# A change to a kernel

A Trainium2 kernel in Tile for eight cores. Each change is traced through the code before it is run; then its result is given, and at the end why.

## The inputs

From the reference program:

~~~python
D_MODEL = 4096
BATCH = 1
SEQ = 256
DEPTH = 1
CTX_LEN = 256
GRID_W = 64
MIX_WIDTH = D_MODEL
RET_WIDTH = MIX_WIDTH // 2
CONV_WIDTH = MIX_WIDTH - RET_WIDTH
RET_HEADS = 8
RET_HEAD_DIM = RET_WIDTH // RET_HEADS
RET_CHUNK = 128
CONV_KERNEL = 31
ROPE_BASE = 10000.0
NORM_EPS = 1e-6
IN_COLS = 4 * RET_WIDTH + 3 * CONV_WIDTH
kernel_name = "hymba_retention_conformer_dit_block"
_drawn_inputs = setup_float32
def setup_float32(seed: int = 0) -> dict:
    key = jax.random.key(0)
    ks = jax.random.split(key, 18)
    f32 = jnp.float32
    nrm = lambda k, s: jax.random.normal(k, s, f32)
    base_decay = jnp.log1p(-(2.0 ** (-5.0 - jnp.arange(RET_HEADS, dtype=f32))))
    return {
        "x": nrm(ks[0], (BATCH, SEQ, D_MODEL)),
        "c": nrm(ks[1], (BATCH, D_MODEL)),
        "ctx": nrm(ks[2], (BATCH, CTX_LEN, D_MODEL)),
        "c_ctx": nrm(ks[3], (D_MODEL,)),
        "ada_w": nrm(ks[4], (DEPTH, D_MODEL, 3 * D_MODEL)) * (0.5 * D_MODEL ** -0.5),
        "ada_b": 0.01 * nrm(ks[5], (DEPTH, 3 * D_MODEL)),
        "pre_norm_g": 1.0 + 0.05 * nrm(ks[6], (DEPTH, D_MODEL)),
        "post_norm_g": 1.0 + 0.05 * nrm(ks[7], (DEPTH, D_MODEL)),
        "w_in": nrm(ks[8], (DEPTH, D_MODEL, IN_COLS)) * (D_MODEL ** -0.5),
        "ret_log_decay_fwd": base_decay[None, :] * (1.0 + 0.1 * nrm(ks[9], (DEPTH, RET_HEADS))),
        "ret_log_decay_bwd": base_decay[None, :] * (1.0 + 0.1 * nrm(ks[10], (DEPTH, RET_HEADS))),
        "ret_gn_g": 1.0 + 0.05 * nrm(ks[11], (DEPTH, RET_WIDTH)),
        "conv_dw_w": nrm(ks[12], (DEPTH, CONV_KERNEL, CONV_WIDTH)) * (CONV_KERNEL ** -0.5),
        "conv_dw_b": 0.01 * nrm(ks[13], (DEPTH, CONV_WIDTH)),
        "conv_ln_g": 1.0 + 0.05 * nrm(ks[14], (DEPTH, CONV_WIDTH)),
        "conv_ln_b": 0.01 * nrm(ks[15], (DEPTH, CONV_WIDTH)),
        "w_out": nrm(ks[16], (DEPTH, MIX_WIDTH, D_MODEL)) * (MIX_WIDTH ** -0.5),
    }
def setup_float32(seed=0):
    import zlib
    import numpy as np
    out = dict(_drawn_inputs(seed))
    spreads = {}
    factors = {'ada_b': 4.012,
     'post_norm_g': 3.779,
     'ret_gn_g': 4.552,
     'conv_dw_b': 8.0,
     'conv_ln_g': 6.079,
     'conv_ln_b': 61.407}
    for name, (base, spread) in spreads.items():
        noise = np.random.default_rng([zlib.crc32(name.encode()), seed]).standard_normal(out[name].shape)
        drawn = base * np.exp(spread * noise) if base else spread * noise
        out[name] = __import__('jax').numpy.asarray(drawn.astype(out[name].dtype))
    for name, factor in factors.items():
        out[name] = (out[name] * factor).astype(out[name].dtype)
    return out
def setup_inputs():
    return {k: jnp.asarray(v).astype(jnp.bfloat16) for k, v in setup_float32(0).items()}
~~~

## The kernel

This version passes the check below.

~~~python
import math
import ml_dtypes
import numpy as np
from concourse import bass, mybir
from concourse.libnrt import PhysicalAddress, get_dma_mask_from_physical, logical_to_physical_core_id
F32 = mybir.dt.float32
BF16 = mybir.dt.bfloat16
Alu = mybir.AluOpType
Act = mybir.ActivationFunctionType
EPS = 1e-6
GROUPS = [list(range(8))]
S8 = ("core_a", "core_b", "hbm")
C_PERM, C_COS, C_SIN = 0, 128, 640
C_N = 1152
C0_ID, C0_SELV, C0_SEL4 = 0, 128, 130
C0_N = 134
def input_shard_spec():
    return {
        "ret_log_decay_fwd": (None, S8),
        "ret_log_decay_bwd": (None, S8),
        "ret_gn_g": (None, S8),
        "conv_dw_w": (None, None, S8),
        "conv_dw_b": (None, S8),
        "conv_ln_g": (None, S8),
        "conv_ln_b": (None, S8),
        "c": (None, S8),
        "c_ctx": (S8,),
        "ada_w": (None, S8, None),
        "w_out": (None, None, S8),
        "post_norm_g": (None, S8),
    }
def _const_tables():
    z = np.zeros((128, C0_N), np.float32)
    z[:, C0_ID:C0_ID + 128] = np.eye(128)
    z[0:32, C0_SELV] = 1.0
    z[32:64, C0_SELV + 1] = 1.0
    for R in range(8):
        for g in range(2):
            z[2 * R + g, C0_SEL4 + g] = 1.0
    t = np.zeros((128, C_N), np.float32)
    for c in range(128):
        t[(c + 64) % 128, C_PERM + c] = 1.0
    tok = np.arange(256, dtype=np.float32)
    pos = [np.floor(tok / 64), tok % 64]
    inv = (10000.0 ** (-np.arange(64, dtype=np.float32) / 64)).astype(np.float32)
    for h in range(2):
        ang = inv[:, None] * pos[h][None, :]
        cs, sn = np.cos(ang), np.sin(ang)
        t[:, C_COS + 256 * h:C_COS + 256 * (h + 1)] = np.concatenate([cs, cs], 0)
        t[:, C_SIN + 256 * h:C_SIN + 256 * (h + 1)] = np.concatenate([-sn, sn], 0)
    return z.astype(ml_dtypes.bfloat16), t.astype(ml_dtypes.bfloat16)
def kernel(tc, ins, outs):
    from contextlib import ExitStack
    with ExitStack() as es:
        _body(tc, ins, outs, es)
def _body(tc, ins, outs, es):
    nc = tc.nc
    ve, ac, pe, gp, sy = nc.vector, nc.scalar, nc.tensor, nc.gpsimd, nc.sync
    out = outs[0]
    x = ins["x"][0].rearrange("(t p) (c r n) -> t p c r n", p=128, c=4, r=8)
    ctx = ins["ctx"][0].rearrange("(t p) (c r n) -> t p c r n", p=128, c=4, r=8)
    ada_w = ins["ada_w"][0].rearrange("(kt p) n -> p kt n", p=128)
    ada_b = ins["ada_b"][0]
    w_in = ins["w_in"][0].rearrange("(kt p) n -> p kt n", p=128)
    w_out = ins["w_out"][0].rearrange("(kt p) n -> p kt n", p=128)
    crow = ins["c"][0].rearrange("(r f) -> r f", f=128)
    ccrow = ins["c_ctx"].rearrange("(r f) -> r f", f=128)
    c0t, c1t = _const_tables()
    c0_d = nc.inline_tensor(c0t, name="consts_a")
    c1_d = nc.inline_tensor(c1t, name="consts_b")
    P = lambda name, bufs=1: es.enter_context(tc.tile_pool(name=name, bufs=bufs))
    pp = P("persist")
    blkp = P("blkp", 19)
    hp = P("hp", 4)
    ep = P("ep", 2)
    tmp = P("tmp", 2)
    latep = P("latep", 4)
    psA = es.enter_context(tc.psum_pool(name="psA", bufs=5))
    psB = es.enter_context(tc.psum_pool(name="psB", bufs=3))
    def T(shape, dt, name):
        return pp.tile(shape, dt, name=name)
    def L(shape, dt, name):
        return latep.tile(shape, dt, name=name, tag="l2k")
    def psb(shape, dt, name):
        return psB.tile(shape, dt, name=name, tag="psB")
    cst0 = T([128, C0_N], BF16, "cst0")
    ac.dma_start(cst0[:], c0_d[:, :])
    v2 = T([8, 128], BF16, "v2")
    vb = T([12, 128], BF16, "vb")
    ac.dma_start(v2[0:4, :], crow)
    ac.dma_start(v2[4:8, :], ccrow)
    DEPTH = 4
    issued, gates = [], []
    def after(ld, ins):
        tc.add_manual_dep(ld.ins, ins.ins.name,
                          mybir.DependencyInfo(mybir.DependencyClass.Sync, mybir.DependencyReason.DATA))
    def bulk(ld):
        if len(issued) >= DEPTH:
            after(ld, issued[-DEPTH])
        for g in gates:
            after(ld, g)
        gates.clear()
        issued.append(ld)
    def blk(view, eng=sy):
        t = blkp.tile([128, 2048], BF16, name="blk", tag="blk")
        a = view.shape[1]
        v = t[:].rearrange("p (a b) -> p a b", a=a)
        for i in range(2):
            s = slice(i * a // 2, (i + 1) * a // 2)
            bulk(eng.dma_start(v[:, s], view[:, s]))
        return v
    def load_ada(c, t, h, eng=sy):
        base = 4096 * t + 1024 * c + 512 * h
        return blk(ada_w[:, :, base:base + 512], eng)
    def load_w(j, kb):
        W[j, kb] = blk(w_in[:, 8 * kb:8 * kb + 8, bass.ds(pid[0] * 256 + 2048 * j, 256)])
    W, ada, pid = {}, {}, []
    xs = T([128, 4, 512], BF16, "xs")
    def load_x(src, g0):
        for t in range(2):
            ld = sy.dma_start(xs[:, g0 + t, :].rearrange("p (c r n) -> p c r n", c=4, r=1), src[t][:, :, bass.ds(pid[0], 1), :])
            if g0 and gates:
                after(ld, gates[0])
    ada[0] = {}
    for h in range(2):
        ada[0][0, h] = load_ada(0, 0, h)
        if h == 0:
            pid.append(sy.partition_id())
            load_x(x, 0)
    brow = ada_b.rearrange("(t c r f) -> t c r f", t=3, c=4, r=8)
    for t in range(2):
        sy.dma_start(vb[4 * t:4 + 4 * t, :].rearrange("c (r f) -> c r f", r=1), brow[t][:, bass.ds(pid[0], 1), :])
    sy.dma_start(vb[8:12, :].rearrange("c (r f) -> c r f", r=1),
                 ins["pre_norm_g"][0].rearrange("(c r f) -> c r f", c=4, r=8)[:, bass.ds(pid[0], 1), :])
    for h in range(2):
        ada[0][1, h] = load_ada(0, 1, h)
    ORD0 = (4, 1, 2, 5, 6, 3, 0)
    ORD = (1, 2, 4, 5, 6, 3, 0)
    load_w(4, 0)
    load_w(1, 0)
    cst = T([128, C_N], BF16, "cst")
    v3 = T([35, 256], BF16, "v3")
    lgr = T([1, 2], BF16, "lgr")
    gbp = T([1, 1024], BF16, "gbp")
    xo = T([128, 2, 512], BF16, "xo")
    ident = cst0[:, C0_ID:C0_ID + 128]
    selv = cst0[:, C0_SELV:C0_SELV + 2]
    perm = cst[:, C_PERM:C_PERM + 128]
    cosT = cst[:, C_COS:C_COS + 512]
    sinT = cst[:, C_SIN:C_SIN + 512]
    H = [hp.tile([128, 8, 512], BF16, name="H", tag="h") for _ in range(4)]
    G = [T([64, 256], BF16, f"G{c}") for c in range(4)]
    sG2 = [T([16, 128], F32, f"sG2{v}") for v in range(2)]
    cc_cm = tc.collective(replica_groups=GROUPS, sems=14,
                          shared_outs=[g[:] for g in sG2] + [g[:] for g in G] + [h[:] for h in H])
    cc = cc_cm.__enter__()
    s_h = [cc.sems[0:2], cc.sems[11:13], cc.sems[2:4], (cc.sems[4], cc.sems[13])]
    s_ss = cc.sems[5:7]
    s_a = cc.sems[7:11]
    ms = tc.manual_schedule(engines={mybir.EngineType.PE})
    ms.__enter__()
    ms2 = tc.manual_schedule(engines={mybir.EngineType.DVE, mybir.EngineType.Activation})
    ms2.__enter__()
    pv = psb([128, 8], BF16, "pv")
    pe.transpose(pv[:], v2[:], ident[0:8, 0:8])
    csM = T([128, 4, 32], BF16, "csM")
    ve.memset(csM[:], 0.0)
    ac.activation(csM[:, :, 0:2], pv[:].rearrange("p (v k) -> p k v", v=2), Act.Silu)
    bT = T([128, 12], F32, "bT")
    def bias_t():
        pvb = psb([128, 12], BF16, "pvb")
        pe.transpose(pvb[:], vb[:], ident[0:12, 0:12])
        ve.tensor_copy(bT[:], pvb[:])
        ve.tensor_scalar_add(bT[:, 4:8], bT[:, 4:8], 1.0)
    cf = T([128, C0_N], F32, "cf")
    ve.tensor_copy(cf[:], cst0[:])
    identf = cf[:, C0_ID:C0_ID + 128]
    mhalf = T([128, 2], F32, "mhalf")
    ve.memset(mhalf[:], -0.5)
    epst = T([128, 1], F32, "epst")
    ve.memset(epst[:], EPS)
    ones = T([128, 128], BF16, "ones")
    ve.memset(ones[:], 1.0)
    onesf = T([128, 128], F32, "onesf")
    ve.memset(onesf[:], 1.0)
    def stats(v):
        ss = tmp.tile([128, 2], F32, name="ss", tag="ss")
        for g in range(2):
            junk = tmp.tile([128, 512], BF16, name="junk", tag="qb")
            ac.activation(junk[:], xs[:, 2 * v + g, :], Act.Square, accum_out=ss[:, g:g + 1])
        pst2 = psb([2, 128], F32, "pst2")
        pe.matmul(pst2[:], lhsT=ss[:], rhs=identf, start=True, stop=True)
        sr2 = tmp.tile([2, 128], F32, name="sr2", tag="sr2")
        ac.copy(sr2[:], pst2[:])
        inc = cc.remote_dma_broadcast_einops(sG2[v][:], sr2[:], remote_sem=s_ss[v], repeat="R p f -> S (R p) f")
        cc.wait_inc(s_ss[v], inc, acquire=[sG2[v][:]])
    stats(0)
    warm = T([128, 1], F32, "warm")
    ac.activation(warm[:], epst[:], Act.Sqrt)
    last_e = [None]
    def ada_mm(c):
        E = ep.tile([128, 8, 2, 128], BF16, name="E", tag="E")
        for t, h in ((0, 0), (0, 1), (1, 0), (1, 1)):
            ps = psb([128, 4, 128], F32, "psada")
            for k in range(4):
                pe.matmul(ps[32 * k:32 * k + 32, :, :], lhsT=csM[:, k, :], rhs=ada[c][t, h][:, k, :],
                          start=True, stop=True, tile_position=(0, 32 * k))
            ve.tensor_copy(E[:, 4 * h:4 * h + 2, t, :], ps[:, 0:2, :])
            last_e[0] = ac.copy(E[:, 4 * h + 2:4 * h + 4, t, :], ps[:, 2:4, :])
        inc = 0
        Ev = E[:].rearrange("p s t q -> p s (t q)")
        for v in range(2):
            inc += cc.remote_dma_broadcast_einops(G[c][32 * v:32 * v + 32, :], Ev[v::32], remote_sem=s_a[c],
                                                  rearrange="R j S f -> S (R j) f")
        cc.wait_inc(s_a[c], inc, acquire=[G[c][:]])
    xT = T([128, 4, 512], BF16, "xT")
    def x_norm(v):
        p4 = psb([128, 2], F32, "p4")
        pe.matmul(p4[:], lhsT=sG2[v][:], rhs=cf[0:16, C0_SEL4:C0_SEL4 + 2], start=True, stop=True)
        rs4 = tmp.tile([128, 2], F32, name="rs4", tag="rs4")
        ac.activation(rs4[:], p4[:], Act.Sqrt, bias=epst[:], scale=1.0 / 4096)
        ve.reciprocal(rs4[:], rs4[:])
        for g in range(2):
            ve.tensor_scalar_mul(xs[:, 2 * v + g, :], xs[:, 2 * v + g, :], rs4[:, g:g + 1])
    def x_transpose(v):
        ps = psb([128, 4, 256], BF16, "pstr")
        for c in range(4):
            for g in range(2):
                pe.transpose(ps[:, c, 128 * g:128 * g + 128], xs[:, 2 * v + g, 128 * c:128 * c + 128], ident)
        ve.tensor_copy(xT[:, 0, 256 * v:256 * v + 256], ps[:, 0, :])
        ac.copy(xT[:, 1:4, 256 * v:256 * v + 256], ps[:, 1:4, :])
    def fold(c):
        ps = psb([128, 2, 2], F32, "psfold")
        for t in range(2):
            pe.matmul(ps[:, t, :], lhsT=G[c][:, 128 * t:128 * t + 128], rhs=selv[0:64, :], start=True, stop=True)
        AS = T([128, 2, 2], F32, f"AS{c}")
        ve.tensor_scalar(AS[:, 1, :], ps[:, 1, :], bT[:, 4 + c:5 + c], bT[:, 8 + c:9 + c], Alu.add, Alu.mult)
        ve.tensor_scalar_add(AS[:, 0, :], ps[:, 0, :], bT[:, c:c + 1])
        hl = tmp.tile([128, 512], BF16, name="hl", tag="hl")
        def mod(v):
            s = slice(256 * v, 256 * v + 256)
            return ve.tensor_scalar(hl[:, s], xT[:, c, s], AS[:, 1, v:v + 1], AS[:, 0, v:v + 1], Alu.mult, Alu.add)
        def send(v):
            sm = s_h[c][v]
            s = slice(256 * v, 256 * v + 256)
            inc = cc.remote_dma_broadcast_einops(H[c][:, :, s], hl[:, s], remote_sem=sm, repeat="R p f -> S p R f")
            cc.wait_inc(sm, inc, acquire=[H[c][:, :, s]])
        if c:
            mod(0)
            send(0)
            mod(1)
            send(1)
        return mod, send
    acc = {g: T([128, 512], F32, f"acc{g}") for g in (0, 1, 2, 3, 4, 5, 6, "kc", "vc")}
    def proj(g, kb):
        j = {"kc": 1, "vc": 2}.get(g, g)
        c0 = 256 if g in ("kc", "vc") else 0
        ps = psA.tile([128, 512], F32, name="psp", tag="psA")
        wt, ht = W[j, kb], H[kb]
        for h in range(2):
            o = ps[:, 256 * h:256 * h + 256]
            for k in range(8):
                if j == 2:
                    pe.matmul(o, lhsT=ht[:, k, c0 + 128 * h:c0 + 128 * h + 128], rhs=wt[:, k, :], start=k == 0, stop=k == 7)
                else:
                    pe.matmul(o, lhsT=wt[:, k, 128 * h:128 * h + 128], rhs=ht[:, k, c0:c0 + 256], start=k == 0, stop=k == 7)
        return ps
    GORD0 = (4, 1, 2, 5, "kc", "vc", 6, 3, 0)
    GORD = (1, 2, "kc", "vc", 4, 5, 6, 3, 0)
    ada_mm(0)
    bias_t()
    gates.append(last_e[0])
    load_x(ctx, 2)
    x_norm(0)
    x_transpose(0)
    mod, send = fold(0)
    gates.append(mod(0))
    for j in ORD0[2:4]:
        load_w(j, 0)
    send(0)
    def tables_a():
        pv3 = psb([128, 2, 36], BF16, "pv3")
        for b in range(2):
            pe.transpose(pv3[:, b, 0:35], v3[:, 128 * b:128 * (b + 1)], ident[0:35, 0:35])
        ve.tensor_copy(v3T[:], pv3[:, :, 0:35])
        ve.tensor_scalar_mul(wch[:], v3T[:, :, 0:31], 0.5)
        plg = psb([128, 2], F32, "plg")
        pe.matmul(plg[:], lhsT=ones[0:1, :], rhs=lgr[:], start=True, stop=True)
        ve.tensor_copy(lgf[:], plg[:])
    v3T = T([128, 2, 35], F32, "v3T")
    wch = T([128, 2, 31], BF16, "wch")
    lgf = T([128, 2], F32, "lgf")
    mask = T([128, 4, 256], F32, "mask")
    ln16 = T([128, 1], F32, "ln16")
    bfb = T([128, 2], F32, "bfb")
    nlgb = T([128, 1], F32, "nlgb")
    D = T([128, 256], F32, "D")
    ve.memset(ln16[:], -math.log(16.0))
    gp.iota(D[:], [[1, 256]], base=0, channel_multiplier=-1, allow_small_or_imprecise_dtypes=True)
    def tables_mask(jt):
        if jt == 0:
            ve.tensor_scalar(bfb[:], lgf[:], 256.0, -math.log(16.0), Alu.mult, Alu.add)
            ve.tensor_scalar_mul(nlgb[:], lgf[:, 1:2], -1.0)
        tt_ = lambda n: tmp.tile([128, 256], F32, name=n, tag="t1k")
        d, p1 = tt_("d"), tt_("p1")
        ve.tensor_scalar_add(d[:], D[:], -128.0 * jt)
        ve.tensor_scalar_max(p1[:], d[:], 0.0)
        ac.activation(mask[:, jt], p1[:], Act.Exp, bias=ln16[:], scale=lgf[:, 0:1])
        p2, e2 = tt_("p2"), tt_("e2")
        ve.tensor_scalar(p2[:], d[:], -1.0, 0.0, Alu.mult, Alu.max)
        ac.activation(e2[:], p2[:], Act.Exp, bias=ln16[:], scale=lgf[:, 1:2])
        ve.tensor_tensor(mask[:, jt], mask[:, jt], e2[:], Alu.add)
        ne, dd = tt_("ne"), tt_("dd")
        ve.tensor_scalar(ne[:], D[:], 128.0 * jt, 1.0 / 16.0, Alu.not_equal, Alu.mult)
        ve.tensor_tensor(mask[:, jt], mask[:, jt], ne[:], Alu.subtract)
        ve.tensor_scalar_add(dd[:], D[:], -128.0 * jt)
        ac.activation(mask[:, 2 + jt], dd[:], Act.Exp, bias=bfb[:, 0:1], scale=lgf[:, 0:1])
        e3 = tt_("e3")
        ac.activation(e3[:], dd[:], Act.Exp, bias=bfb[:, 1:2], scale=nlgb[:])
        ve.tensor_tensor(mask[:, 2 + jt], mask[:, 2 + jt], e3[:], Alu.add)
    dg = T([128, 2, 31, 128], BF16, "dg")
    def build_dg(b, i):
        s = slice(8 * i, min(31, 8 * i + 8))
        n = s.stop - s.start
        ve.tensor_tensor(dg[:, b, s], wch[:, b, s].unsqueeze(2).to_broadcast([128, n, 128]),
                         ident.unsqueeze(1).to_broadcast([128, n, 128]), Alu.mult)
    def store(g, kb, ps):
        if kb == 0:
            ac.copy(acc[g][:], ps[:])
        else:
            ve.tensor_tensor(acc[g][:], ps[:], acc[g][:], Alu.add)
    for kb in range(3):
        for i, g in enumerate(GORD if kb else GORD0):
            if i == 0:
                ada[kb + 1] = {}
                for t, h in ((0, 0), (0, 1), (1, 0), (1, 1)):
                    ada[kb + 1][t, h] = load_ada(kb + 1, t, h)
                for j in (ORD[2:] if kb else ORD0[4:]):
                    load_w(j, kb)
                if kb == 1:
                    sy.dma_start(v3[0:31, :], ins["conv_dw_w"][0])
                    sy.dma_start(v3[31:32, :], ins["conv_dw_b"][:, :])
                    sy.dma_start(v3[32:33, :], ins["conv_ln_g"][:, :])
                    sy.dma_start(v3[33:34, :], ins["conv_ln_b"][:, :])
                    sy.dma_start(v3[34:35, :], ins["ret_gn_g"][:, :])
                    sy.dma_start(lgr[:, 0:1], ins["ret_log_decay_fwd"][:, :])
                    sy.dma_start(lgr[:, 1:2], ins["ret_log_decay_bwd"][:, :])
                    sy.dma_start(gbp[:, 512:1024], ins["post_norm_g"][:, :])
                for j in (ORD[:2] if kb < 2 else (4, 5)):
                    load_w(j, kb + 1)
            store(g, kb, proj(g, kb))
            if kb == 0 and i == 0:
                stats(1)
            if kb == 0 and i == 1:
                x_norm(1)
            if kb == 0 and i == 2:
                x_transpose(1)
                mod(1)
                send(1)
            if i == (3 if kb else 4):
                ada_mm(kb + 1)
            if i == (5 if kb else 6):
                fold(kb + 1)
            if kb == 1 and i == 6:
                tables_a()
            if kb == 2 and i in (6, 7):
                tables_mask(i - 6)
            if kb == 1 and i > 6:
                build_dg(0, i - 7)
            if kb == 2 and (i < 3 or i > 5):
                n = i + 2 if i < 3 else i - 1
                build_dg(n // 4, n % 4)
    ms2.__exit__(None, None, None)
    for j in (6, 3, 0, 1, 2):
        load_w(j, 3)
    after(sy.dma_start(cst[:], c1_d[:, :]), issued[-1])
    wo = {}
    def load_wo(b):
        wo[b] = blk(w_out[:, 4 * b:4 * b + 4, :])
    cc_cm.__exit__(None, None, None)
    stG = L([8, 512], F32, "stG")
    Gg = T([32, 512], BF16, "Gg")
    Mc = hp.tile([128, 8, 512], BF16, name="Mc", tag="h")
    Mr = hp.tile([128, 8, 2, 256], BF16, name="Mr", tag="h")
    cc_cm = tc.collective(replica_groups=GROUPS, sems=5, shared_outs=[stG[:], Gg[:], Mc[:], Mr[:]])
    cc = cc_cm.__enter__()
    def fin(g):
        return proj(g, 3)
    psa = fin(4)
    ve.tensor_tensor(acc[4][:], psa[:], acc[4][:], Alu.add)
    psb_ = fin(5)
    ve.tensor_tensor(acc[5][:], psb_[:], acc[5][:], Alu.add)
    ac.activation(acc[5][:], acc[5][:], Act.Tanh, scale=0.5)
    up = T([128, 2, 288], BF16, "up")
    ve.memset(up[:, :, 0:16], 0.0)
    ve.memset(up[:, :, 270:288], 0.0)
    for b in (1, 0):
        s = slice(256 * b, 256 * b + 256)
        ve.scalar_tensor_tensor(up[:, b, 15:271], acc[5][:, s], 1.0, acc[4][:, s], Alu.add, Alu.mult)
    for b in range(4, 6):
        load_wo(b)
    gblk = {}
    def load_gate(b):
        gblk[b] = blk(ada_w[:, :, 8192 + 512 * b:8192 + 512 * b + 512])
    ps6 = fin(6)
    ve.tensor_tensor(acc[6][:], ps6[:], acc[6][:], Alu.add)
    sgc = acc[6]
    ac.activation(sgc[:], acc[6][:], Act.Silu)
    pc = psA.tile([128, 512], F32, name="pc", tag="psA")
    yc = L([128, 2, 512], BF16, "yc")
    for b in range(2):
        s = slice(256 * b, 256 * b + 256)
        for t in range(31):
            pe.matmul(pc[:, s], lhsT=dg[:, b, t, :], rhs=up[:, b, t:t + 256], start=t == 0, stop=t == 30)
        ac.activation(yc[:, 0, s], pc[:, s], Act.Identity, bias=v3T[:, b, 31:32])
        ac.activation(yc[:, 1, s], pc[:, s], Act.Square, bias=v3T[:, b, 31:32])
    ps3 = fin(3)
    ve.tensor_tensor(acc[3][:], ps3[:], acc[3][:], Alu.add)
    sgr = acc[3]
    ac.activation(sgr[:], acc[3][:], Act.Silu)
    kT = T([128, 2, 512], BF16, "kT")
    vv = T([128, 2, 512], BF16, "vv")
    qT = T([128, 2, 256], BF16, "qT")
    def rope_a(ps, a):
        qb = tmp.tile([128, 512], BF16, name="qb", tag="qr")
        ve.tensor_tensor(qb[:], ps[:], a[:], Alu.add)
        return qb
    def rope_b(qb, dst):
        pr = psA.tile([128, 512], F32, name="pr", tag="psA")
        for h in range(2):
            pe.matmul(pr[:, 256 * h:256 * h + 256], lhsT=perm, rhs=qb[:, 256 * h:256 * h + 256], start=True, stop=True)
        t1 = tmp.tile([128, 512], BF16, name="t1", tag="qb")
        ve.tensor_tensor(t1[:], qb[:], cosT, Alu.mult)
        t2 = tmp.tile([128, 512], BF16, name="t2", tag="qb")
        ve.tensor_tensor(t2[:], pr[:], sinT, Alu.mult)
        ve.tensor_tensor(dst, t1[:].rearrange("p (h t) -> p h t", h=2), t2[:].rearrange("p (h t) -> p h t", h=2), Alu.add)
    Eg = [ep.tile([128, 8, 256], BF16, name="Eg", tag="E") for _ in range(2)]
    def gate_mm(b):
        psg = psb([128, 512], F32, "psg")
        for k in range(4):
            pe.matmul(psg[32 * k:32 * k + 32, :], lhsT=csM[:, k, :], rhs=gblk[b][:, k, :],
                      start=True, stop=True, tile_position=(0, 32 * k))
        for i in range(2):
            ac.copy(Eg[i][:, b, :], psg[:, 256 * i:256 * i + 256])
    pst = psb([1, 512], F32, "pst")
    for w in range(2):
        for b in range(2):
            pe.matmul(pst[:, 256 * w:256 * w + 256], lhsT=ones[:, 0:1], rhs=yc[:, w, 256 * b:256 * b + 256], start=b == 0, stop=b == 1)
    st1 = L([1, 512], F32, "st1")
    ac.copy(st1[:], pst[:])
    inc = cc.remote_dma_broadcast_einops(stG[:], st1[:], remote_sem=cc.sems[0], repeat="R p f -> S (R p) f")
    cc.wait_inc(cc.sems[0], inc, acquire=[stG[:]])
    for b in range(6, 8):
        load_wo(b)
    for b in range(8):
        load_gate(b)
    after(sy.dma_start(gbp[:, 0:512], ada_b[bass.ds(pid[0] * 512 + 8192, 512)].unsqueeze(0)), issued[-1])
    after(sy.dma_start(xo[:], ins["x"][0].rearrange("(t p) n -> p t n", p=128)[:, :, bass.ds(pid[0] * 512, 512)]), issued[-1])
    qq = rope_a(fin(0), acc[0])
    gate_mm(0)
    gate_mm(1)
    qk = rope_a(fin(1), acc[1])
    rope_b(qq, qT[:])
    gate_mm(2)
    gate_mm(3)
    def meanvar(p, n, name):
        mv = T([128, 2, 2], F32, name + "mv")
        ve.tensor_scalar_mul(mv[:], p[:], 1.0 / n)
        var = T([128, 2], F32, name + "var")
        ve.tensor_tensor(var[:], mv[:, 0, :], mv[:, 0, :], Alu.mult)
        ve.tensor_tensor(var[:], mv[:, 1, :], var[:], Alu.subtract)
        ve.tensor_scalar(var[:], var[:], 0.0, EPS, Alu.max, Alu.add)
        gp.tensor_tensor(mv[:, 1, :], var[:], mhalf[:], Alu.pow)
        ve.tensor_tensor(mv[:, 0, :], mv[:, 0, :], mv[:, 1, :], Alu.mult)
        dia = L([128, 2, 2, 128], F32, name + "dia")
        rep = psb([128, 2, 256], F32, name + "rep")
        mv_gn[0] = mv
        return dia, rep
    mv_gn = [None]
    def replicate(dia, rep, mv, tt):
        for w in range(2):
            ve.tensor_scalar_mul(dia[:, tt, w, :], identf, mv[:, 1 - w, tt:tt + 1])
        pe.matmul(rep[:, :, 128 * tt:128 * tt + 128], lhsT=onesf[:], rhs=dia[:, tt], start=True, stop=True)
    bc2 = lambda t, w: t[:, w, :].unsqueeze(1).to_broadcast([128, 2, 256])
    h2 = lambda t: t[:].rearrange("p (h t) -> p h t", h=2)
    pstc = psb([128, 2, 2], F32, "pstc")
    for w in range(2):
        for tt in range(2):
            pe.matmul(pstc[:, w, tt:tt + 1], lhsT=stG[:, 256 * w + 128 * tt:256 * w + 128 * tt + 128], rhs=onesf[0:8, 0:1], start=True, stop=True)
    dia, rep = meanvar(pstc, 2048.0, "ln")
    ps = fin("kc")
    ve.tensor_tensor(kT[:, :, 256:512], ps[:].rearrange("p (h t) -> p h t", h=2),
                     acc["kc"][:].rearrange("p (h t) -> p h t", h=2), Alu.add)
    rope_b(qk, kT[:, :, 0:256])
    for tt in range(2):
        replicate(dia, rep, mv_gn[0], tt)
    z = acc[4][:].rearrange("p (h t) -> p h t", h=2)
    ve.tensor_tensor(z, h2(yc[:, 0]), bc2(rep, 0), Alu.mult)
    ve.tensor_tensor(z, z, bc2(rep, 1), Alu.subtract)
    for b in range(2):
        ac.activation(z[:, b], z[:, b], Act.Silu, bias=v3T[:, b, 33:34], scale=v3T[:, b, 32:33])
    mixc = T([128, 512], BF16, "mixc")
    ve.tensor_tensor(h2(mixc), z, h2(sgc), Alu.mult)
    def gather_mix(M, m, sm):
        inc = cc.remote_dma_broadcast_einops(M[:], m[:], remote_sem=sm, repeat="R p f -> S p R f")
        cc.wait_inc(sm, inc, acquire=[M[:]])
    gather_mix(Mc, mixc, cc.sems[1])
    gate_mm(4)
    gate_mm(5)
    ps = fin(2)
    ve.tensor_tensor(vv[:, 0], ps[:], acc[2][:], Alu.add)
    gate_mm(6)
    gate_mm(7)
    PT = L([128, 4, 256], BF16, "PT")
    for jh in range(2):
        ps = psA.tile([128, 512], F32, name="pss", tag="psA")
        for j2 in range(2):
            jt = 2 * jh + j2
            for h in range(2):
                pe.matmul(ps[:, 256 * j2:256 * j2 + 256], lhsT=kT[:, h, 128 * jt:128 * jt + 128], rhs=qT[:, h, :],
                          start=h == 0, stop=h == 1)
        ve.tensor_tensor(PT[:, 2 * jh:2 * jh + 2, :], ps[:].rearrange("p (j t) -> p j t", j=2), mask[:, 2 * jh:2 * jh + 2, :], Alu.mult)
    inc = 0
    for i in range(2):
        inc += cc.remote_dma_broadcast_einops(Gg[:, 256 * i:256 * i + 256], Eg[i][0::32], remote_sem=cc.sems[3],
                                              rearrange="R j S f -> S (R j) f")
    cc.wait_inc(cc.sems[3], inc, acquire=[Gg[:]])
    ps = fin("vc")
    ve.tensor_tensor(vv[:, 1], ps[:], acc["vc"][:], Alu.add)
    for b in range(0, 4):
        load_wo(b)
    pr = psA.tile([128, 512], F32, name="pret", tag="psA")
    for e in range(2):
        for jt in range(4):
            src = vv[:, jt // 2, 256 * (jt % 2) + 128 * e:256 * (jt % 2) + 128 * e + 128]
            pe.matmul(pr[:, 256 * e:256 * e + 256], lhsT=src, rhs=PT[:, jt, :], start=jt == 0, stop=jt == 3)
    rt = L([128, 2, 512], BF16, "rt")
    ve.tensor_copy(rt[:, 0], pr[:])
    ac.activation(rt[:, 1], pr[:], Act.Square)
    pstg = psb([128, 2, 2], F32, "pstg")
    for w in range(2):
        for tt in range(2):
            for e in range(2):
                pe.matmul(pstg[:, w, tt:tt + 1], lhsT=rt[:, w, 256 * e + 128 * tt:256 * e + 128 * tt + 128], rhs=ones[:, 0:1],
                          start=e == 0, stop=e == 1)
    dia, rep2 = meanvar(pstg, 256.0, "gn")
    z2 = acc[5][:].rearrange("p (h t) -> p h t", h=2)
    mixr = T([128, 2, 2, 128], BF16, "mixr")
    def ret_out(tt):
        ts = slice(128 * tt, 128 * tt + 128)
        replicate(dia, rep2, mv_gn[0], tt)
        bct = lambda w: rep2[:, w, ts].unsqueeze(1).to_broadcast([128, 2, 128])
        ve.tensor_tensor(z2[:, :, ts], h2(rt[:, 0])[:, :, ts], bct(0), Alu.mult)
        ve.tensor_tensor(z2[:, :, ts], z2[:, :, ts], bct(1), Alu.subtract)
        for b in range(2):
            ve.scalar_tensor_tensor(mixr[:, tt, b, :], z2[:, b, ts], v3T[:, b, 34:35], sgr[:, 256 * b + 128 * tt:256 * b + 128 * tt + 128],
                                    Alu.mult, Alu.mult)
        sm = cc.sems[2 if tt == 0 else 4]
        inc = cc.remote_dma_broadcast_einops(Mr[:, :, tt, :], mixr[:, tt].rearrange("p b t -> p (b t)"), remote_sem=sm, repeat="R p f -> S p R f")
        cc.wait_inc(sm, inc, acquire=[Mr[:, :, tt, :]])
    py = [psA.tile([128, 512], F32, name="py", tag="psA") for _ in range(2)]
    def oproj(half, tt, rs=range(8)):
        for R in rs:
            for b in range(2):
                i = 2 * R + b
                w = wo[(4 if half == 0 else 0) + i // 4]
                pe.matmul(py[tt][:], lhsT=Mc[:, R, 256 * b + 128 * tt:256 * b + 128 * tt + 128] if half == 0 else Mr[:, R, tt, 128 * b:128 * b + 128], rhs=w[:, i % 4, :],
                          start=half == 0 and i == 0, stop=half == 1 and i == 15)
    oproj(0, 0)
    ret_out(0)
    oproj(0, 1, range(4))
    ret_out(1)
    oproj(0, 1, range(4, 8))
    cc_cm.__exit__(None, None, None)
    F = [hp.tile([128, 8, 512], BF16, name="F", tag="h") for _ in range(2)]
    sG = [T([8, 128], F32, f"sG{tt}") for tt in range(2)]
    for f in F:
        ve.memset(f[:], 0.0)
    cc_cm = tc.collective(replica_groups=GROUPS, sems=4, shared_outs=[f[:] for f in F] + [s[:] for s in sG])
    cc = cc_cm.__enter__()
    psg2 = psb([128, 512], F32, "psg2")
    pe.matmul(psg2[:], lhsT=ones[0:32, :], rhs=Gg[:], start=True, stop=False)
    pe.matmul(psg2[:], lhsT=ones[0:1, :], rhs=gbp[:, 0:512], start=False, stop=True)
    pgp = psb([128, 512], F32, "pgp")
    pe.matmul(pgp[:], lhsT=ones[0:1, :], rhs=gbp[:, 512:1024], start=True, stop=True)
    pgs = acc[2]
    ac.copy(pgs[:], pgp[:])
    gpr = acc["kc"]
    ve.tensor_tensor(gpr[:], psg2[:], pgs[:], Alu.mult)
    on8c = T([8, 1], F32, "on8c")
    ve.memset(on8c[:], 1.0)
    ssy, pt, rr, fo, sr = {}, {}, {}, {}, {}
    def row_stats(tt):
        sq = tmp.tile([128, 512], BF16, name="sq", tag="qb")
        ssy[tt] = T([128, 1], F32, f"ssy{tt}")
        ac.activation(sq[:], py[tt][:], Act.Square, accum_out=ssy[tt][:])
        ve.tensor_tensor(acc[tt][:], py[tt][:], gpr[:], Alu.mult)
    def row_send(tt):
        pt = psb([1, 128], F32, "pt")
        pe.matmul(pt[:], lhsT=ssy[tt][:], rhs=identf, start=True, stop=True)
        sr = T([1, 128], F32, f"sr{tt}")
        ac.copy(sr[:], pt[:])
        inc = cc.remote_dma_broadcast_einops(sG[tt][:], sr[:], remote_sem=cc.sems[2 * tt], repeat="R p f -> S (R p) f")
        cc.wait_inc(cc.sems[2 * tt], inc, acquire=[sG[tt][:]])
    def row_rs(tt):
        pt2 = psb([128, 1], F32, "pt2")
        pe.matmul(pt2[:], lhsT=sG[tt][:], rhs=on8c[:], start=True, stop=True)
        rr = T([128, 1], F32, f"rr{tt}")
        ac.activation(rr[:], pt2[:], Act.Sqrt, bias=epst[:], scale=1.0 / 4096)
        ve.reciprocal(rr[:], rr[:])
        fo[tt] = T([128, 512], BF16, f"fo{tt}")
        ve.scalar_tensor_tensor(fo[tt][:], acc[tt][:], rr[:], xo[:, tt], Alu.mult, Alu.add)
    def send_home(tt):
        sm = cc.sems[2 * tt + 1]
        for arm in tc.SwitchCoreId([mybir.EngineType.Pool], n=512):
            me = arm.logical % 8
            phys = [logical_to_physical_core_id(arm.logical - me + r, arm.node_id_4, trn_type="TRN2") for r in range(8)]
            masks = [get_dma_mask_from_physical(p, phys[0]) for p in phys]
            home = PhysicalAddress.from_phys(phys[0])
            cc.remote_dma(F[tt][:, me, :], fo[tt][:], remote_sem=sm, pid=home.pnc, routing_id=home.rid, dma_engine_mask=masks[me])
            if me == 0:
                cc.wait_inc(sm, sum(bin(m).count("1") for m in masks), acquire=[F[tt][:]])
    def store_out(tt):
        sy.dma_start(out[0, 128 * tt:128 * tt + 128, :], F[tt][:].rearrange("p r f -> p (r f)"))
    oproj(1, 0)
    row_stats(0)
    oproj(1, 1, range(0, 2))
    row_send(0)
    oproj(1, 1, range(2, 7))
    row_rs(0)
    oproj(1, 1, range(7, 8))
    row_stats(1)
    row_send(1)
    send_home(0)
    store_out(0)
    row_rs(1)
    send_home(1)
    store_out(1)
    cc_cm.__exit__(None, None, None)
    ms.__exit__(None, None, None)
~~~

## The check

Each version is built for the chip and then run in the instruction-level simulator with its race detector on. The run must end, and the outputs must be finite and agree with the reference within bounds. A version can fail by a data race, a semaphore race, a deadlock, NaN or inf, wrong values, a read of memory that it has not written, or a refusal by the build. The simulator fills memory that was never written with NaN and refuses most reads of bytes that still belong to an earlier tile. Tile gives a tile its slot at its first write; tiles of one tag take their slots in the order in which the code first writes them, while other ready work may be reordered; a deadlock over slots is found when the kernel is built.

## Change 1, to the kernel above

~~~diff
--- before.py
+++ after.py
@@ -329,6 +329,7 @@
             ac.copy(acc[g][:], ps[:])
         else:
             ve.tensor_tensor(acc[g][:], ps[:], acc[g][:], Alu.add)
+    stats(1)
     for kb in range(3):
         for i, g in enumerate(GORD if kb else GORD0):
             if i == 0:
@@ -350,26 +351,24 @@
                     load_w(j, kb + 1)
             store(g, kb, proj(g, kb))
             if kb == 0 and i == 0:
-                stats(1)
+                x_norm(1)
             if kb == 0 and i == 1:
-                x_norm(1)
-            if kb == 0 and i == 2:
                 x_transpose(1)
                 mod(1)
                 send(1)
-            if i == (3 if kb else 4):
+            if i == 3:
                 ada_mm(kb + 1)
-            if i == (5 if kb else 6):
+            if i == 5:
                 fold(kb + 1)
-            if kb == 1 and i == 6:
+            if kb == 0 and i == 6:
                 tables_a()
-            if kb == 2 and i in (6, 7):
-                tables_mask(i - 6)
-            if kb == 1 and i > 6:
+            if kb == 0 and i > 6:
                 build_dg(0, i - 7)
-            if kb == 2 and (i < 3 or i > 5):
-                n = i + 2 if i < 3 else i - 1
+            if kb == 1 and i in (0, 1, 4, 6, 7, 8):
+                n = (0, 1, 4, 6, 7, 8).index(i) + 2
                 build_dg(n // 4, n % 4)
+            if kb == 2 and i in (0, 1):
+                tables_mask(i)
     ms2.__exit__(None, None, None)
     for j in (6, 3, 0, 1, 2):
         load_w(j, 3)
@@ -492,6 +491,10 @@
     ve.tensor_tensor(kT[:, :, 256:512], ps[:].rearrange("p (h t) -> p h t", h=2),
                      acc["kc"][:].rearrange("p (h t) -> p h t", h=2), Alu.add)
     rope_b(qk, kT[:, :, 0:256])
+    gate_mm(4)
+    gate_mm(5)
+    ps = fin(2)
+    ve.tensor_tensor(vv[:, 0], ps[:], acc[2][:], Alu.add)
     for tt in range(2):
         replicate(dia, rep, mv_gn[0], tt)
     z = acc[4][:].rearrange("p (h t) -> p h t", h=2)
@@ -505,10 +508,6 @@
         inc = cc.remote_dma_broadcast_einops(M[:], m[:], remote_sem=sm, repeat="R p f -> S p R f")
         cc.wait_inc(sm, inc, acquire=[M[:]])
     gather_mix(Mc, mixc, cc.sems[1])
-    gate_mm(4)
-    gate_mm(5)
-    ps = fin(2)
-    ve.tensor_tensor(vv[:, 0], ps[:], acc[2][:], Alu.add)
     gate_mm(6)
     gate_mm(7)
     PT = L([128, 4, 256], BF16, "PT")
@@ -537,6 +536,15 @@
     rt = L([128, 2, 512], BF16, "rt")
     ve.tensor_copy(rt[:, 0], pr[:])
     ac.activation(rt[:, 1], pr[:], Act.Square)
+    py = [psA.tile([128, 512], F32, name="py", tag="psA") for _ in range(2)]
+    def oproj(half, tt, rs=range(8)):
+        for R in rs:
+            for b in range(2):
+                i = 2 * R + b
+                w = wo[(4 if half == 0 else 0) + i // 4]
+                pe.matmul(py[tt][:], lhsT=Mc[:, R, 256 * b + 128 * tt:256 * b + 128 * tt + 128] if half == 0 else Mr[:, R, tt, 128 * b:128 * b + 128], rhs=w[:, i % 4, :],
+                          start=half == 0 and i == 0, stop=half == 1 and i == 15)
+    oproj(0, 0, range(3))
     pstg = psb([128, 2, 2], F32, "pstg")
     for w in range(2):
         for tt in range(2):
@@ -558,15 +566,7 @@
         sm = cc.sems[2 if tt == 0 else 4]
         inc = cc.remote_dma_broadcast_einops(Mr[:, :, tt, :], mixr[:, tt].rearrange("p b t -> p (b t)"), remote_sem=sm, repeat="R p f -> S p R f")
         cc.wait_inc(sm, inc, acquire=[Mr[:, :, tt, :]])
-    py = [psA.tile([128, 512], F32, name="py", tag="psA") for _ in range(2)]
-    def oproj(half, tt, rs=range(8)):
-        for R in rs:
-            for b in range(2):
-                i = 2 * R + b
-                w = wo[(4 if half == 0 else 0) + i // 4]
-                pe.matmul(py[tt][:], lhsT=Mc[:, R, 256 * b + 128 * tt:256 * b + 128 * tt + 128] if half == 0 else Mr[:, R, tt, 128 * b:128 * b + 128], rhs=w[:, i % 4, :],
-                          start=half == 0 and i == 0, stop=half == 1 and i == 15)
-    oproj(0, 0)
+    oproj(0, 0, range(3, 8))
     ret_out(0)
     oproj(0, 1, range(4))
     ret_out(1)
~~~

### Trace

1. The diff, hunk by hunk.
   - Before the `kb` loop: `stats(1)` is added. It touches `xs[:, 2:4]`, `ss`, the psB tile `pst2`, `sr2`, `sG2[1]` and `s_ss[1]`.
   - Loop, kb 0: `x_norm(1)` moves from i=1 to i=0, and `x_transpose(1)`, `mod(1)`, `send(1)` from i=2 to i=1 (psB, `xs`, `xT`, `hl`, `H[0]`).
   - Loop, kb 0: `ada_mm(1)` moves from i=4 to i=3, and `fold(1)` from i=6 to i=5.
   - `tables_a()` moves from kb 1, i=6 to kb 0, i=6 (`v3`, `lgr`, `v3T`, `wch`, `lgf`). The `build_dg` calls move up by one `kb`, and `tables_mask` goes to kb 2, i=0 and 1.
   - Tail: `gate_mm(4)`, `gate_mm(5)` and `fin(2)` move ahead of the `replicate` pair (psB, psA, `vv[:, 0]`).
   - `py` and `oproj` are defined earlier, and `oproj(0, 0)` splits into `range(3)` before `pstg` and `range(3, 8)` after it (psA, `Mc`, `wo`).

2. `stats(1)` first. It reads `xs[:, 2 + g, :]`, written by `load_x(ctx, 2)`, which stands after `bias_t()` and so still precedes the call. The load is gated on `last_e[0]`, the last E copy of `ada_mm(0)`, which runs earlier. Could the PE matmul of `pst2`, now ahead of `proj(4, 0)`, wait on something that needs that projection? Its inputs are `ss`, from ScalarE squares of `xs`, and `identf`, both written before the loop. No cycle arises. `s_ss[1]` still gets one send and one `wait_inc`.

3. `x_norm(1)` at i=0 reads `sG2[1][:]`, the area acquired by the `cc.wait_inc(s_ss[v], inc, acquire=[sG2[v][:]])` of `stats(1)`, now before the loop. `x_transpose(1)` at i=1 follows `x_norm(1)` at i=0. `mod(1)` writes `hl[:, 256:512]` of the `hl` of `fold(0)`. The next `hl` comes from `fold(1)` at i=5, after `send(1)` at i=1. The two `hl` buffers suffice.
   - At kb 0, i=1 the projection is group 1, which reads `ht[:, k, 0:256]`. Group "kc" stands at i=4 and reads columns 256 to 512, sent at i=1. The order of send before use is kept.

4. `ada_mm(1)` at i=3 of kb 0 reads `ada[1]`, loaded at i=0 of the same trip. `fold(1)` at i=5 follows it. For kb 1 and 2 the numbers 3 and 5 are unchanged. Writer and reader keep their order.

5. Next, `tables_a()` under `if kb == 0 and i == 6:`. Its first instruction is `pe.transpose(pv3[:, b, 0:35], v3[:, 128 * b:128 * (b + 1)], ident[0:35, 0:35])`, and further down `pe.matmul(plg[:], lhsT=ones[0:1, :], rhs=lgr[:], ...)`. Who writes `v3` and `lgr` before that?
   - `v3 = T([35, 256], BF16, "v3")` and `lgr = T([1, 2], BF16, "lgr")` only create the tiles. No memset covers either.
   - The only writers are `sy.dma_start(v3[0:31, :], ins["conv_dw_w"][0])` and its neighbours, through `sy.dma_start(lgr[:, 1:2], ...)`. They stand inside `if i == 0:` under `if kb == 1:`. The diff leaves that condition alone: its hunk begins below it, at `load_w(j, kb + 1)`.
   - Trips in order: kb=0, i=0 issues the `ada[1]` loads, the W loads and no `v3` load. kb=0, i=6 calls `tables_a()`. kb=0, i=7 and 8 call `build_dg(0, 0)` and `build_dg(0, 1)`. Only then does kb=1, i=0 issue the DMAs into `v3` and `lgr`.
   - In the version before, the call at kb=1, i=6 came after the loads at kb=1, i=0. The move by one `kb` carried the readers past the writers.

6. Could the scheduler place the loads ahead of the transpose anyway? Dependencies follow the order in which accesses are traced. With the read traced first, a later DMA into `v3` becomes a write after a read, which must wait for the transpose, so no reordering can rescue it. PE is also in `manual_schedule`, so the transpose sits between the kb=0 projections of i=6 and i=7. A tile gets its slot at its first write, and for `v3` and `lgr` that write does not exist at the read. The read therefore meets memory with no owner or bytes never written, on every schedule and on all eight cores.

7. How far would it spread? `v3T`, `wch` and `lgf` derive from those bytes, and nothing recomputes them, since `tables_a()` is called once. `dg`, the masks and the biases would all carry NaN. The first event is the read itself, ahead of any NaN in an output.

8. The rest of the loop. `build_dg` at kb=0 covers n=0 and 1. At kb=1 the tuple `(0, 1, 4, 6, 7, 8).index(i) + 2` gives 2 to 7, so i=8 gives `build_dg(1, 3)`, taps 24 to 30. All eight pieces of `dg` are built once. `tables_mask(0)` at kb 2, i=0 sets `bfb` and `nlgb` before `tables_mask(1)`. Coverage is complete, apart from the bad source.

9. The tail. `gate_mm(4)` and `gate_mm(5)` now write their psB tiles before `replicate` first writes `rep`. Since slots follow first writes, the order is psg, psg, rep in three slots; each psg is freed by its two `ac.copy` reads. `fin(2)` takes a psA slot freed by its add into `vv`. `W[2, 3]` and `gblk[4]`, `gblk[5]` are loaded earlier in the code, and `acc[2]` is not reused until `pgs`.

10. `oproj(0, 0, range(3))` uses i=0 to 5, hence `wo[4]` and `wo[5]`, loaded by `for b in range(4, 6)`. `start` is set only at i=0, and `py[0]` has its bank to itself, because `pstg` lies in psB. The Trainium skill's PSUM page limits a `first_mm` clear to the 2 KiB bank holding the output, so the interleaved `pstg` groups leave the open sum alone. `Mc` is acquired by `gather_mix` before this point. psA then holds `pret` and `py[0]`, with `py[1]` first written later, within five buffers.

11. Weighing. The tail and the earlier `stats(1)` show no fault. The moved `tables_a()` reads `v3` and `lgr` in the `kb` trip before their only writers, which is certain on every schedule. The forecast is a stop on a read of unwritten memory. A build refusal or NaN would be another face of the same read, and less likely to be the report.

Verdict before the run: it reads memory that it has not written, or goes out of bounds (chance of passing: 3 in 100).

### Result

The version read memory that it had not written, or went out of bounds.

~~~text
concourse.bass_interp.WorkerFailure: Worker process crashed during simulation: 1 (exit code 1), 2 (exit code 1), 4 (exit code 1), 5 (exit code 1), 6 (exit code 1), 7 (exit code 1), 8 (exit code 1)
Worker 1 raised RuntimeError: Attempt to read data for sbuf tensor lgr_152 (id: 18) accessed memory that's uninitialized
(The other workers' errors are in this exception's `raised`, and on stderr.)
~~~

## Trying a fix

Step 5 found it: the message's `lgr_152` on Worker 1 is the `lgr` read by the `plg` matmul of `tables_a()`. Moving the `if kb == 1:` load group to trip 0 supplies `lgr` and the equally late `v3`, and keeps the early tables.

~~~diff
--- before.py
+++ after.py
@@ -339,5 +339,5 @@
                 for j in (ORD[2:] if kb else ORD0[4:]):
                     load_w(j, kb)
-                if kb == 1:
+                if kb == 0:
                     sy.dma_start(v3[0:31, :], ins["conv_dw_w"][0])
                     sy.dma_start(v3[31:32, :], ins["conv_dw_b"][:, :])
~~~

All seven writers of `v3` and `lgr` now stand at kb 0, i=0, ahead of `tables_a()` at i=6, and cover all 35 rows and both columns. `gbp` moves with them and has no earlier reader. No tile, semaphore slot or blk slot is added. The remaining risk is a fault in the tail or the earlier sends that the first stop hid; steps 9 and 10 count psB and psA within their slots, so passing is likely. Chance of passing: 88 in 100.

The patched version passed the check.

The pass confirms that with the eight loads at `kb == 0`, `i == 0` the early `tables_a()` runs clean in the simulator; the patched version was not run on a chip. The patch cures the fault. It gives up no part of the change; the loads only stand a trip earlier among the `sy` loads. Just before the `kb` loop would serve too.

## Why change 1 failed

The deciding rule, that a version can fail by a read of memory that it has not written, comes from the check. Before the change the call stood at `kb == 1`, `i == 6`, after the loads at `kb == 1`, `i == 0`, which protected both tiles. A chip would be harmed too (not run): it would compute `lgf`, `v3T` and `wch` from whatever SBUF held, and nothing rewrites them.

The trace in hindsight. Step 5 decided it, and its trip order holds when recounted. So do the eight `build_dg` pieces of step 8 (two at kb=0, six at kb=1) and `wo[4]`, `wo[5]` for i=0 to 5 in step 10.

Step 6's "on all eight cores" is likely: the worker list names seven workers, without worker 3, and only worker 1's error is printed. Step 7's spread of NaN was not seen, since the run stopped at the read. The message names `lgr`, although the transpose of `v3` stands before the `plg` matmul on the PE; the printed lines do not show why `v3` was not reported first, so its late loads rest on the code alone.

The pass of the patched version settles for the simulator the doubts about the earlier `stats(1)`, the tail's slots and the split `oproj`; that version keeps all of them.

To carry over. When a helper call moves to an earlier loop trip, list every tile it reads and check that each tile's writers, which may be loads under their own trip condition, still come earlier in the code.
